# Start step and pace of the attention, Fourier and pair-preparation work interleaved with the prompt projection

A Trainium2 kernel in Tile, reviewed for correctness before it was run.

## The reference

~~~python
import math
import jax, jax.numpy as jnp
from jax import lax
import numpy as np
D_MODEL = 1024
BATCH = 1
SEQ = 512
DEPTH = 2
DEC_BATCH = 1
DEC_SEQ = 1024
PAST_LEN = 128
N_HEADS = 8
N_KV_HEADS = 2
HEAD_DIM = 64
ATT_WIDTH = N_HEADS * HEAD_DIM
KV_WIDTH = N_KV_HEADS * HEAD_DIM
WINDOW = 128
BLOCK = 128
ROPE_DIM = HEAD_DIM // 4
ROPE_THETA = 500000.0
F_GROUPS = 4
F_GROUP_DIM = 128
F_WIDTH = F_GROUPS * F_GROUP_DIM
PLE_DIM = 256
EPS = 1e-6
SPLITS = [ATT_WIDTH, KV_WIDTH, KV_WIDTH, ATT_WIDTH, F_WIDTH, F_WIDTH, D_MODEL, D_MODEL]
IN_WIDTH = sum(SPLITS)
SPLIT_IDX = list(np.cumsum(SPLITS)[:-1])
kernel_name = "hybrid_window_gqa_fnet_gated_encoder"
def rmsnorm(x, g):
    xf = x.astype(jnp.float32)
    y = xf * lax.rsqrt(jnp.mean(xf * xf, axis=-1, keepdims=True) + EPS)
    return (y * g.astype(jnp.float32)).astype(x.dtype)
def partial_rope(x, pos):
    half = ROPE_DIM // 2
    inv_freq = ROPE_THETA ** (-jnp.arange(0, ROPE_DIM, 2, dtype=jnp.float32) / ROPE_DIM)
    ang = pos.astype(jnp.float32)[:, None] * inv_freq[None, :]
    cos = jnp.cos(ang)[None, :, None, :].astype(x.dtype)
    sin = jnp.sin(ang)[None, :, None, :].astype(x.dtype)
    x1 = x[..., :half]
    x2 = x[..., half:ROPE_DIM]
    return jnp.concatenate([x1 * cos - x2 * sin, x2 * cos + x1 * sin, x[..., ROPE_DIM:]], axis=-1)
def band_attention(q, k, v, sink):
    B, S = q.shape[0], q.shape[1]
    nb = S // BLOCK
    R = N_HEADS // N_KV_HEADS
    qb = q.reshape(B, nb, BLOCK, N_KV_HEADS, R, HEAD_DIM)
    pad = ((0, 0), (BLOCK, BLOCK), (0, 0), (0, 0))
    kp = jnp.pad(k, pad).reshape(B, nb + 2, BLOCK, N_KV_HEADS, HEAD_DIM)
    vp = jnp.pad(v, pad).reshape(B, nb + 2, BLOCK, N_KV_HEADS, HEAD_DIM)
    kw = jnp.concatenate([kp[:, :-2], kp[:, 1:-1], kp[:, 2:]], axis=2)
    vw = jnp.concatenate([vp[:, :-2], vp[:, 1:-1], vp[:, 2:]], axis=2)
    s = jnp.einsum('bnqgrd,bnkgd->bngrqk', qb, kw).astype(jnp.float32) * (1.0 / math.sqrt(HEAD_DIM))
    qi = jnp.arange(BLOCK)[:, None]
    ki = jnp.arange(3 * BLOCK)[None, :]
    rel = ki - BLOCK - qi
    jpos = jnp.arange(nb)[:, None, None] * BLOCK + (ki - BLOCK)[None]
    valid = (jnp.abs(rel)[None] <= WINDOW) & (jpos >= 0) & (jpos < S)
    s = jnp.where(valid[None, :, None, None], s, -1e30)
    sk = sink.astype(jnp.float32).reshape(N_KV_HEADS, R)[None, None, :, :, None, None]
    m = jnp.maximum(jnp.max(s, axis=-1, keepdims=True), sk)
    e = jnp.exp(s - m)
    pr = (e / (jnp.sum(e, axis=-1, keepdims=True) + jnp.exp(sk - m))).astype(v.dtype)
    o = jnp.einsum('bngrqk,bnkgd->bnqgrd', pr, vw)
    return o.reshape(B, S, ATT_WIDTH)
def fourier_mix(u, w_fmix):
    B, S = u.shape[0], u.shape[1]
    ug = u.reshape(B, S, F_GROUPS, F_GROUP_DIM).astype(jnp.float32)
    f = jnp.real(jnp.fft.fft2(ug, axes=(1, 3), norm='ortho')).astype(u.dtype)
    y = jnp.einsum('bsgc,gcd->bsgd', f, w_fmix)
    return y.reshape(B, S, F_WIDTH)
def trunk(x, p, ln1, w_in, sink, w_fmix, w_ao, w_fo, w_out, w_pe, ln_pg, w_pg, ln_f):
    B, S, _ = x.shape
    pos = jnp.arange(S)
    h = x
    for i in range(DEPTH):
        hn = rmsnorm(h, ln1[i])
        z = hn @ w_in[i]
        q, k, v, ga, uf, gf, mga, mgf = jnp.split(z, SPLIT_IDX, axis=-1)
        q = partial_rope(q.reshape(B, S, N_HEADS, HEAD_DIM), pos)
        k = partial_rope(k.reshape(B, S, N_KV_HEADS, HEAD_DIM), pos)
        v = v.reshape(B, S, N_KV_HEADS, HEAD_DIM)
        a = band_attention(q, k, v, sink[i]) * jax.nn.silu(ga)
        f = fourier_mix(uf, w_fmix[i]) * jax.nn.silu(gf)
        merged = jax.nn.sigmoid(mga) * (a @ w_ao[i]) + jax.nn.sigmoid(mgf) * (f @ w_fo[i])
        h = h + merged @ w_out[i]
        gate = jax.nn.sigmoid(rmsnorm(h, ln_pg[i]) @ w_pg[i])
        h = h + (p[i].astype(h.dtype) @ w_pe[i]) * gate
    return rmsnorm(h, ln_f)
def setup_inputs(seed: int = 0) -> dict:
    key = jax.random.key(seed)
    ks = jax.random.split(key, 16)
    f32 = jnp.float32
    nrm = lambda k, shape, scale: jax.random.normal(k, shape, f32) * scale
    return {
        "x_prompt": nrm(ks[0], (BATCH, SEQ, D_MODEL), 1.0),
        "x_sample": nrm(ks[1], (DEC_BATCH, DEC_SEQ, D_MODEL), 1.0),
        "p_prompt": nrm(ks[2], (DEPTH, BATCH, SEQ, PLE_DIM), 1.0),
        "p_sample": nrm(ks[3], (DEPTH, DEC_BATCH, DEC_SEQ, PLE_DIM), 1.0),
        "ln1": 1.0 + nrm(ks[4], (DEPTH, D_MODEL), 0.01),
        "w_in": nrm(ks[5], (DEPTH, D_MODEL, IN_WIDTH), D_MODEL ** -0.5),
        "sink": nrm(ks[6], (DEPTH, N_HEADS), 0.5),
        "w_fmix": nrm(ks[7], (DEPTH, F_GROUPS, F_GROUP_DIM, F_GROUP_DIM), F_GROUP_DIM ** -0.5),
        "w_ao": nrm(ks[8], (DEPTH, ATT_WIDTH, D_MODEL), ATT_WIDTH ** -0.5),
        "w_fo": nrm(ks[9], (DEPTH, F_WIDTH, D_MODEL), F_WIDTH ** -0.5),
        "w_out": nrm(ks[10], (DEPTH, D_MODEL, D_MODEL), 0.5 * D_MODEL ** -0.5),
        "w_pe": nrm(ks[11], (DEPTH, PLE_DIM, D_MODEL), 0.5 * PLE_DIM ** -0.5),
        "ln_pg": 1.0 + nrm(ks[12], (DEPTH, D_MODEL), 0.01),
        "w_pg": nrm(ks[13], (DEPTH, D_MODEL, D_MODEL), D_MODEL ** -0.5),
        "ln_f": 1.0 + nrm(ks[14], (D_MODEL,), 0.01),
    }
def reference(x_prompt, x_sample, p_prompt, p_sample, ln1, w_in, sink, w_fmix, w_ao, w_fo,
              w_out, w_pe, ln_pg, w_pg, ln_f):
    y_prompt = trunk(x_prompt, p_prompt, ln1, w_in, sink, w_fmix, w_ao, w_fo, w_out, w_pe, ln_pg, w_pg, ln_f)
    y_sample = trunk(x_sample, p_sample, ln1, w_in, sink, w_fmix, w_ao, w_fo, w_out, w_pe, ln_pg, w_pg, ln_f)
    return (y_prompt, y_sample)
_drawn_inputs = setup_inputs
def setup_inputs(seed=0):
    import zlib
    import numpy as np
    out = dict(_drawn_inputs(seed))
    spreads = {}
    factors = {'ln1': 8.0, 'sink': 8.0, 'ln_pg': 8.0, 'ln_f': 5.745}
    for name, (base, spread) in spreads.items():
        noise = np.random.default_rng([zlib.crc32(name.encode()), seed]).standard_normal(out[name].shape)
        drawn = base * np.exp(spread * noise) if base else spread * noise
        out[name] = __import__('jax').numpy.asarray(drawn.astype(out[name].dtype))
    for name, factor in factors.items():
        out[name] = (out[name] * factor).astype(out[name].dtype)
    return out
~~~

## The kernel before

This version produced NaN or inf:

~~~text
NonfiniteError: gu0_88 has 49152 nan elements, 75%
~~~

~~~python
import math
from contextlib import ExitStack
import numpy as np
import concourse.bass as bass
import concourse.tile as tile
from concourse import mybir
from concourse._compat import with_exitstack
F32 = mybir.dt.float32
F32R = mybir.dt.float32r
I32 = mybir.dt.int32
AF = mybir.ActivationFunctionType
ALU = mybir.AluOpType
PSUM = bass.MemoryType.PSUM
DRAM = bass.MemoryType.DRAM
P = 128
D = 1024
KD = D // P
DEPTH = 2
T = 512
SEQS = ((0, 512, (0,)), (1, 1024, (1, 2)))
CHUNK_SEQ = (0, 1, 1)
CHUNK_POS = (0, 0, 512)
NCH = 3
EPS = 1e-6
MT_K, MT_V, MT_Q, MT_GA, MT_U, MT_GF, MT_G = 0, 1, 2, 6, 10, 14, 18
NMT = 34
PAIR = (1, 2)
BUFS = dict(act=45, scr=16, tiny=12, stat=20)
PS_BUFS = dict(mm=3, sc=2, o=1, misc=2)
@with_exitstack
def trunk(ctx: ExitStack, tc: tile.TileContext, x, p, w_in, w_af, w_out, w_pe, w_pg, w_fm,
          ln, sink, rope, ident, mask, dftc, tab0, tab1, alt, y):
    nc = tc.nc
    V, S, G, PE, SY = nc.vector, nc.scalar, nc.gpsimd, nc.tensor, nc.sync
    cpool = ctx.enter_context(tc.tile_pool(name="const", bufs=1))
    sb = ctx.enter_context(tc.tile_pool(name="sb", bufs=1))
    ps = ctx.enter_context(tc.tile_pool(name="ps", bufs=1, space=PSUM))
    dr = ctx.enter_context(tc.tile_pool(name="dr", bufs=1, space=DRAM))
    count, turn = [0], [0]
    def nm(s):
        count[0] += 1
        return f"{s}{count[0]}"
    def sbt(shape, dt, tag, bufs=None):
        return sb.tile(shape, dt, tag=tag, name=nm(tag), bufs=bufs or BUFS[tag])
    def scr():
        return sbt([P, T], F32, "scr")
    def big(shape, dt=F32):
        return sbt(shape, dt, "act")
    def pst(tag):
        return ps.tile([P, T], F32, tag=tag, name=nm(tag), bufs=PS_BUFS[tag])
    def any_ps():
        turn[0] += 1
        return pst(("mm", "sc", "mm", "sc", "mm", "o")[turn[0] % 6])
    def mm_ps():
        return pst("mm")
    def dram(shape, name):
        return dr.tile(shape, F32, tag=name, name=name)
    def f(t):
        return t.bitcast(F32)
    def hi_lo(hi, lo, src, lo_eng):
        S.copy(hi, src)
        lo_eng.tensor_tensor(lo, src, f(hi), op=ALU.subtract)
    def halves(src, lo_eng):
        t = big([P, 2, T], F32R)
        hi_lo(t[:, 0, :], t[:, 1, :], src, lo_eng)
        return t
    def mm3_steps(out, ws, xs, each):
        n = len(ws)
        for i, ((wh, wl), (xh, xl)) in enumerate(zip(ws, xs)):
            PE.matmul(out, wh, xh, start=i == 0, stop=False)
            PE.matmul(out, wh, xl, start=False, stop=False)
            PE.matmul(out, wl, xh, start=False, stop=i == n - 1)
            if (i + 1) % each == 0 and i + 1 < n:
                yield
    def mm3(out, ws, xs):
        for _ in mm3_steps(out, ws, xs, len(ws)):
            pass
    def const(src, shape, name):
        t = cpool.tile(shape, F32, tag=name, name=name)
        SY.dma_start(t, src)
        return t
    ln_sb = const(ln, [P, 5, KD], "ln_sb")
    mean_sb = cpool.tile([P, 1], F32, tag="mean_sb", name="mean_sb")
    V.memset(mean_sb, 1.0 / D)
    ident_sb = cpool.tile([P, P], F32, tag="ident_sb", name="ident_sb")
    mask_sb = cpool.tile([P, 3 * P], F32, tag="mask_sb", name="mask_sb")
    sink_sb = cpool.tile([P, DEPTH, 8], F32, tag="sink_sb", name="sink_sb")
    nsink_sb = cpool.tile([P, DEPTH, 8], F32, tag="nsink_sb", name="nsink_sb")
    dftc_sb = cpool.tile([P, 2, 2, P], F32R, tag="dftc_sb", name="dftc_sb")
    alt_sb = cpool.tile([P, 2], F32R, tag="alt_sb", name="alt_sb")
    def late_constants():
        SY.dma_start(mask_sb, mask)
        SY.dma_start(sink_sb, sink.partition_broadcast(P))
        V.tensor_scalar_mul(nsink_sb, sink_sb, -1.0)
        raw = big([P, 2, P])
        SY.dma_start(raw, dftc)
        hi_lo(dftc_sb[:, :, 0, :], dftc_sb[:, :, 1, :], raw, V)
        raw = big([P, 2])
        SY.dma_start(raw, alt)
        V.tensor_copy(alt_sb, raw)
    H = [dram([KD, P, T], f"h{c}") for c in range(NCH)]
    Q = [dram([P, 8, T], f"q{c}") for c in range(NCH)]
    K = [dram([P, 2, 2, s[1]], f"k{s[0]}") for s in SEQS]
    VV = [dram([s[1] // P, P, 2 * P], f"v{s[0]}") for s in SEQS]
    U = [dram([4, P, s[1]], f"u{s[0]}") for s in SEQS]
    GU = [dram([8, P, T], f"gu{c}") for c in range(NCH)]
    GT = [dram([2 * KD, P, T], f"gt{c}") for c in range(NCH)]
    FX = [dram([P, 8, T], f"fx{c}") for c in range(NCH)]
    CW = dram([P, 2, 2, 4 * P], "cw")
    TAB = [dram([P, 4, 2, s[1] // 512, s[1] // 4], f"tab{s[0]}") for s in SEQS]
    PL = [dram([KD, P, T], f"pl{c}") for c in range(NCH)]
    class Weights:
        def __init__(self, sources, engs):
            self.sources, self.engs, self.raw, self.w, self.at = sources, engs, {}, {}, 0
        def load(self, i):
            if i < len(self.sources):
                self.raw[i] = big([P, KD, P])
                for r in (slice(0, 4), slice(4, 8)):
                    SY.dma_start(self.raw[i][:, r], self.sources[i][:, r])
        def split(self, i):
            if i < len(self.sources):
                self.w[i] = []
                for r, eng in zip((slice(0, 4), slice(4, 8)), self.engs):
                    t = big([P, 2, 4, P], F32R)
                    hi_lo(t[:, 0], t[:, 1], self.raw[i][:, r], eng)
                    self.w[i] += [(t[:, 0, k, :], t[:, 1, k, :]) for k in range(4)]
        def start(self):
            self.load(0)
            self.load(1)
            self.split(0)
        def get(self):
            i = self.at
            self.at += 1
            self.load(i + 2)
            self.split(i + 1)
            return self.w.pop(i)
    class Pair:
        ORDER = ("A11", "S2", "S1", "S3", "A12", "A22", "S4")
        def __init__(self, sources):
            self.sources, self.a, self.w = sources, {}, {}
        def load(self, p):
            if 2 * p < len(self.sources):
                r0, r1 = big([P, KD, P]), big([P, KD, P])
                SY.dma_start(r0, self.sources[2 * p])
                SY.dma_start(r1, self.sources[2 * p + 1])
                self.a[p] = dict(A11=r0[:, :4], A12=r0[:, 4:], A21=r1[:, :4], A22=r1[:, 4:])
        def prepare(self, n):
            for b in range(len(self.w), min(n + 1, 7 * (len(self.sources) // 2))):
                p, i = divmod(b, 7)
                a, name = self.a[p], self.ORDER[i]
                if name == "S2":
                    a["S1"], a["S2"] = sbt([P, 4, P], F32, "scr"), sbt([P, 4, P], F32, "scr")
                    G.tensor_tensor(a["S1"], a["A21"], a["A22"], op=ALU.add)
                    G.tensor_tensor(a["S2"], a["S1"], a["A11"], op=ALU.subtract)
                elif name == "S3":
                    a["S3"] = sbt([P, 4, P], F32, "scr")
                    G.tensor_tensor(a["S3"], a["A11"], a["A21"], op=ALU.subtract)
                elif name == "S4":
                    a["S4"] = a["S2"]
                    G.tensor_tensor(a["S4"], a["A12"], a["S2"], op=ALU.subtract)
                t = big([P, 2, 4, P], F32R)
                hi_lo(t[:, 0], t[:, 1], a[name], V if i % 2 else G)
                self.w[b] = [(t[:, 0, k, :], t[:, 1, k, :]) for k in range(4)]
        def steps(self, p, x, finish, lead):
            a, b, c = pst("mm"), pst("mm"), pst("mm")
            def product(i, bank, xs, first):
                if i == 2:
                    self.load(p + 1)
                self.prepare(7 * p + i + lead)
                for k, ((wh, wl), (xh, xl)) in enumerate(zip(self.w[7 * p + i], x[xs])):
                    for n, (w, v) in enumerate(((wh, xh), (wh, xl), (wl, xh))):
                        PE.matmul(bank, w, v, start=first and k == 0 and n == 0, stop=k == 3 and n == 2,
                                  skip_group_check=True)
                    if k == 1:
                        yield
            yield from product(0, a, "B11", True)
            s1 = scr()
            S.copy(s1, a)
            yield
            yield from product(1, b, "T2", True)
            q = scr()
            V.tensor_tensor(q, b, s1, op=ALU.add)
            yield
            yield from product(2, c, "T1", True)
            yield
            yield from product(3, b, "T3", False)
            v = scr()
            V.tensor_tensor(v, b, s1, op=ALU.add)
            yield
            yield from product(4, a, "B21", False)
            finish(0, 0, a, False)
            V.tensor_tensor(v, c, v, op=ALU.add)
            finish(1, 1, v, True)
            yield
            yield from product(5, b, "T4", False)
            V.tensor_tensor(s1, b, s1, op=ALU.add)
            finish(1, 0, s1, True)
            yield
            yield from product(6, c, "B22", False)
            V.tensor_tensor(q, c, q, op=ALU.add)
            finish(0, 1, q, True)
            yield
    late = []
    def after(n, fn):
        late.append([n, fn])
    def tick():
        due = [e for e in late if e[0] <= 1]
        late[:] = [e for e in late if e[0] > 1]
        for e in late:
            e[0] -= 1
        for _, fn in due:
            fn()
    def split(h, gain, k):
        t = big([P, 2, T], F32R)
        g = ln_sb[:, gain, k : k + 1]
        S.activation(t[:, 0, :], h, AF.Copy, scale=g)
        V.scalar_tensor_tensor(t[:, 1, :], h, g, f(t[:, 0, :]), op0=ALU.mult, op1=ALU.subtract)
        return t[:, 0, :], t[:, 1, :]
    class Norm:
        def __init__(self):
            self.acc = None
        def add(self, h, eng=G):
            if self.acc is None:
                self.acc = scr()
                S.activation(self.acc, h, AF.Square)
            else:
                sq = scr()
                S.activation(sq, h, AF.Square)
                eng.tensor_tensor(self.acc, self.acc, sq, op=ALU.add)
        def stats(self):
            st = pst("misc")
            for j in range(4):
                PE.matmul(st[:, j : j + 1], self.acc[:, j * P : (j + 1) * P], mean_sb, start=True, stop=True)
            v, r, z = (sbt([P, 4], F32, "tiny") for _ in range(3))
            V.tensor_scalar(v, st[:, 0:4], EPS, None, op0=ALU.add)
            V.tensor_scalar(r.bitcast(I32), v.bitcast(I32), 1, None, op0=ALU.arith_shift_right)
            V.tensor_scalar(r.bitcast(I32), r.bitcast(I32), -1.0, float(0x5F3759DF), op0=ALU.mult, op1=ALU.add)
            for _ in range(3):
                V.scalar_tensor_tensor(z, r, -0.5, r, op0=ALU.mult, op1=ALU.mult)
                V.tensor_tensor(z, z, v, op=ALU.mult)
                V.scalar_tensor_tensor(r, z, 1.5, r, op0=ALU.add, op1=ALU.mult)
            self.r = r
        def scale(self):
            rb_ps, r = pst("misc"), self.r
            for j in range(4):
                PE.transpose(rb_ps[:, j * P : (j + 1) * P], r[:, j : j + 1].to_broadcast([P, P]), ident_sb)
            rb = scr()
            V.tensor_copy(rb, rb_ps)
            return rb
    def normed(h, k, gain, rb):
        V.scalar_tensor_tensor(h, h, ln_sb[:, gain, k : k + 1], rb, op0=ALU.mult, op1=ALU.mult)
    def two(t):
        return t[:, 0, :], t[:, 1, :]
    def pair_parts(x, b11, b12, b21, b22):
        t1, t2 = scr(), scr()
        x["B11"].append(two(halves(b11, V)))
        G.tensor_tensor(t1, b12, b11, op=ALU.subtract)
        G.tensor_tensor(t2, b22, t1, op=ALU.subtract)
        x["T2"].append(two(halves(t2, V)))
        x["T1"].append(two(halves(t1, V)))
        G.tensor_tensor(b12, b22, b12, op=ALU.subtract)
        x["T3"].append(two(halves(b12, V)))
        x["B21"].append(two(halves(b21, V)))
        G.tensor_tensor(b21, b21, t2, op=ALU.subtract)
        x["T4"].append(two(halves(b21, V)))
        x["B22"].append(two(halves(b22, V)))
    def pair_normed(x, gain, rbs, tile, rows):
        for k in rows:
            hs = [[tile(i, kk) for i in range(2)] for kk in (k, k + 4)]
            for j in range(2):
                for i in range(2):
                    normed(hs[j][i], k + 4 * j, gain, rbs[i])
            yield
            pair_parts(x, hs[0][0], hs[0][1], hs[1][0], hs[1][1])
            yield
    class Projection:
        def __init__(self, l, chunks):
            self.rope = {}
            for i in range(2):
                for c in chunks:
                    self.rope[c, i] = big([P, 2, T])
                    at = slice(CHUNK_POS[c], CHUNK_POS[c] + T)
                    SY.dma_start(self.rope[c, i], rope[i, :, :, at].rearrange("i p t -> p i t"))
        def roped(self, out, c, i):
            a, b = scr(), scr()
            V.tensor_tensor(a, out, self.rope[c, i][:, 0, :], op=ALU.mult)
            V.stream_shuffle(b, out, [j ^ 8 if i else j ^ 1 for j in range(32)])
            G.tensor_tensor(b, b, self.rope[c, i][:, 1, :], op=ALU.mult)
            V.tensor_tensor(a, a, b, op=ALU.add)
            return halves(a, V)
        def transposed(self, a, c):
            s, pos = CHUNK_SEQ[c], CHUNK_POS[c]
            tp = pst("misc")
            for j in range(4):
                PE.transpose(tp[:, j * P : (j + 1) * P], a[:, j * P : (j + 1) * P], ident_sb)
            t = big([P, 4, 4, 64], F32R)
            tv = tp.rearrange("p (j h d) -> p j h d", j=4, h=2)
            S.copy(t[:, :, 0:4:3, :], tv)
            V.tensor_tensor(t[:, :, 1:3, :], tv, f(t[:, :, 0:4:3, :]), op=ALU.subtract)
            SY.dma_start(VV[s][pos // P : pos // P + 4].rearrange("j p d -> p j d"),
                         f(t).rearrange("p j h d -> p j (h d)"))
        def finish(self, m, c, out, in_sbuf):
            s, pos = CHUNK_SEQ[c], CHUNK_POS[c]
            def copied():
                if in_sbuf:
                    return out
                a = scr()
                S.copy(a, out)
                return a
            if m == MT_K:
                t = self.roped(out, c, 0)
                for r in (0, 64):
                    for kv in range(2):
                        SY.dma_start(K[s][r : r + 64, kv, :, pos : pos + T], f(t)[64 * kv : 64 * kv + 64])
            elif m == MT_V:
                a = copied()
                after(1, lambda: self.transposed(a, c))
            elif m < MT_GA:
                t = self.roped(out, c, 1) if m == MT_Q else halves(out, V)
                for i in range(2):
                    r = 64 * i + 16 * (m - MT_Q)
                    SY.dma_start(Q[c][r : r + 16].rearrange("d h t -> (d h) t"), f(t)[:, i, :])
            elif MT_U <= m < MT_GF:
                SY.dma_start(U[s][m - MT_U, :, pos : pos + T], copied())
            elif m < MT_G:
                b = scr()
                S.activation(b, out, AF.Tanh, scale=0.5)
                V.scalar_tensor_tensor(b, b, 1.0, out, op0=ALU.add, op1=ALU.mult)
                SY.dma_start(GU[c][m - MT_GA if m < MT_U else 4 + m - MT_GF], b)
            else:
                a = out if in_sbuf else scr()
                S.activation(a, out, AF.Tanh, scale=0.5)
                SY.dma_start(GT[c][m - MT_G], a)
    def first_prompt(parts):
        us, n = [], Norm()
        for k in range(0, KD, 2):
            us.append(big([P, 2, T]))
            SY.dma_start(us[-1], x[0, k : k + 2].rearrange("k p t -> p k t"))
        yield
        for k in range(KD):
            n.add(us[k // 2][:, k % 2, :], V)
            yield
        n.stats()
        yield
        yield from prompt_normed(parts, 0, n, us)
    def prompt_normed(parts, l, n, hs):
        rb = n.scale()
        yield
        for k in range(KD):
            h = hs[k // 2][:, k % 2, :]
            normed(h, k, l, rb)
            parts.append(two(halves(h, V)))
            yield
    def project_prompt(l, parts, ws):
        p = Projection(l, (0,))
        for m in range(NMT):
            w, out = ws.get(), mm_ps()
            yield from mm3_steps(out, w, parts, 2)
            tick()
            p.finish(m, 0, out, False)
            yield
    def project_pair(l, x, ws):
        p = Projection(l, PAIR)
        for m in range(0, NMT, 2):
            for _ in ws.steps(m // 2, x, lambda i, j, out, sb: p.finish(m + i, PAIR[j], out, sb),
                              4 if m < MT_GA else 2):
                tick()
                yield
    def mixed(c, tiles, parts):
        for k in tiles:
            t = scr()
            SY.dma_start(t, FX[c][:, k, :])
            yield
            parts[c].append(two(halves(t, V)))
    def merge(l, chunks, parts, ws, bank, groups):
        last = l == DEPTH - 1
        merged = {c: [] for c in chunks}
        outs = {c: [] for c in chunks}
        for m in range(KD):
            w = ws.get()
            for c in chunks:
                ga, gf = scr(), scr()
                SY.dma_start(ga, GT[c][2 * m])
                SY.dma_start(gf, GT[c][2 * m + 1])
                ao, fo = bank(), bank()
                mm3(ao, w[:4], parts[c][:4])
                yield
                mm3(fo, w[4:], parts[c][4:])
                V.scalar_tensor_tensor(ga, ga, 1.0, ao, op0=ALU.add, op1=ALU.mult)
                V.scalar_tensor_tensor(gf, gf, 1.0, fo, op0=ALU.add, op1=ALU.mult)
                if len(chunks) == 1:
                    G.tensor_tensor(gf, ga, gf, op=ALU.add)
                    outs[c].append(two(halves(gf, V)))
                else:
                    if m % 2 == 0:
                        merged[c].append(big([P, 2, T]))
                    G.tensor_tensor(merged[c][-1][:, m % 2, :], ga, gf, op=ALU.add)
                yield
        if len(chunks) > 1:
            for c in chunks:
                outs[c] = [two(halves(merged[c][k // 2][:, k % 2, :], V)) for k in range(KD)]
        hs, norm, rb = {c: [] for c in chunks}, {c: Norm() for c in chunks}, {}
        for m in range(KD):
            w = ws.get()
            for c in chunks:
                out = bank()
                old = scr()
                SY.dma_start(old, x[c, m] if l == 0 else H[c][m])
                yield from mm3_steps(out, w, outs[c], 4)
                if m % 2 == 0:
                    hs[c].append(big([P, 2, T]))
                h = hs[c][-1][:, m % 2, :]
                V.scalar_tensor_tensor(h, out, 0.25, old, op0=ALU.mult, op1=ALU.add)
                norm[c].add(h)
                yield
        parts = {c: [split(hs[c][k // 2][:, k % 2, :], 2 + l, k) for k in range(KD)] for c in chunks}
        norm2, norm = norm, {c: Norm() for c in chunks}
        def finish(m, c, out):
            if m == 0:
                rb[c] = norm2[c].scale()
            pl, a = scr(), scr()
            SY.dma_start(pl, PL[c][m])
            V.tensor_tensor(a, out, rb[c], op=ALU.mult)
            S.activation(a, a, AF.Tanh, scale=0.5)
            V.scalar_tensor_tensor(a, a, 1.0, pl, op0=ALU.add, op1=ALU.mult)
            h = hs[c][m // 2][:, m % 2, :]
            V.scalar_tensor_tensor(h, a, 0.5, h, op0=ALU.mult, op1=ALU.add)
            norm[c].add(h, V if m > 3 else G)
            if not last:
                SY.dma_start(H[c][m], h)
        def result(c):
            norm[c].stats()
            r = norm[c].scale()
            for m in range(KD):
                o, h, g = scr(), hs[c][m // 2][:, m % 2, :], ln_sb[:, 4, m : m + 1]
                if m % 3 == 2:
                    S.activation(h, h, AF.Copy, scale=g)
                    G.tensor_tensor(o, h, r, op=ALU.mult)
                else:
                    V.scalar_tensor_tensor(o, h, g, r, op0=ALU.mult, op1=ALU.mult)
                SY.dma_start(y[c, m], o)
        for group in groups:
            for m in range(KD):
                w = ws.get()
                for c in group:
                    out = bank()
                    yield from mm3_steps(out, w, parts[c], 4)
                    tick()
                    if m == 0:
                        norm2[c].stats()
                        after(min(2, len(group)), lambda c=c, out=out: finish(0, c, out))
                    else:
                        finish(m, c, out)
                    yield
            if last:
                for c in group:
                    result(c)
        done.append((hs, norm))
    def embed(l):
        def load(c):
            raw = big([P, 2, T])
            SY.dma_start(raw, p[l, c].rearrange("k p t -> p k t"))
            return raw
        ws, raws = {}, []
        for k in range(2):
            raws.append(big([P, 2, T]))
            SY.dma_start(raws[-1], w_pe[l, k].rearrange("p (i d) -> p i d", i=2))
        raw = load(0)
        yield
        yield
        for k in range(2):
            for i in range(2):
                ws[k, i] = halves(raws[k][:, i, :], G)
        yield
        for c in range(NCH):
            ts = [halves(raw[:, k, :], V) for k in range(2)]
            parts = [(t[:, 0, :], t[:, 1, :]) for t in ts]
            yield
            for m in range(KD):
                if m == 4 and c + 1 < NCH:
                    raw = load(c + 1)
                o = slice(m % 4 * P, m % 4 * P + P)
                out = pst("mm")
                mm3(out, [(ws[k, m // 4][:, 0, o], ws[k, m // 4][:, 1, o]) for k in range(2)], parts)
                a = scr()
                S.copy(a, out)
                SY.dma_start(PL[c][m], a)
                yield
    def attention(l, chunks, slim):
        units = [(c, b, kv) for c in chunks for b in range(4) for kv in range(2)]
        blocks = {}
        lo, up = slice(0, 64), slice(64, 128)
        def window(c, b):
            qb, n_blocks = CHUNK_POS[c] // P + b, SEQS[CHUNK_SEQ[c]][1] // P
            return qb, max(qb - 1, 0), min(qb + 2, n_blocks)
        def load(u):
            c, b, kv = units[u]
            s, (qb, k0, k1) = CHUNK_SEQ[c], window(c, b)
            if kv == 0:
                blocks[c, b] = {}
            q = sbt([P, 4, P], F32R, "scr")
            SY.dma_start(f(q), Q[c][:, 4 * kv : 4 * kv + 4, b * P : (b + 1) * P])
            kw = big([P, 2, (k1 - k0) * P], F32R)
            SY.dma_start(f(kw), K[s][:, kv, :, k0 * P : k1 * P])
            blocks[c, b][kv] = dict(kw=kw, q=q)
            if kv == 0:
                vw = big([P, k1 - k0, 2 * P], F32R)
                SY.dma_start(f(vw), VV[s][k0:k1].rearrange("j p d -> p j d"))
                blocks[c, b]["vw"] = vw
        def scores(u):
            c, b, kv = units[u]
            qb, k0, k1 = window(c, b)
            W = (k1 - k0) * P
            msk = mask_sb[:, (k0 - qb + 1) * P : (k1 - qb + 1) * P]
            q, kw = blocks[c, b][kv]["q"], blocks[c, b][kv]["kw"]
            mx, nmx, rs, es, rd = (sbt([P, 4], F32, "stat") for _ in range(5))
            probs = []
            for i in range(4):
                head = 4 * kv + i
                sc = pst("sc")
                for j in range(2):
                    PE.matmul(sc[:, :W], q[:, i, :], kw[:, j, :], start=j == 0, stop=j == 1)
                if i % 2 == 0:
                    t = big([P, 2, W])
                pr, e = t[:, i % 2, :], slice(i, i + 1)
                probs.append(pr)
                V.tensor_tensor_reduce(out=pr, in0=sc[:, :W], in1=msk, scale=1.0, scalar=-3.0e38,
                                       op0=ALU.add, op1=ALU.max, accum_out=mx[:, e])
                V.scalar_tensor_tensor(nmx[:, e], mx[:, e], -0.125, nsink_sb[:, l, head : head + 1],
                                       op0=ALU.mult, op1=ALU.min)
                S.activation(pr, pr, AF.Exp, bias=nmx[:, e], scale=0.125, accum_out=rs[:, e])
                if i % 2:
                    yield
            V.tensor_tensor(es, sink_sb[:, l, 4 * kv : 4 * kv + 4], nmx, op=ALU.add)
            S.activation(es, es, AF.Exp)
            V.tensor_tensor(rd, rs, es, op=ALU.add)
            V.reciprocal(rd, rd)
            for i, pr in enumerate(probs):
                S.activation(pr, pr, AF.Copy, scale=rd[:, i : i + 1])
            blocks[c, b][kv]["probs"] = probs
        def values(u):
            c, b, kv = units[u]
            _, k0, k1 = window(c, b)
            nk, vw, probs = k1 - k0, blocks[c, b]["vw"], blocks[c, b][kv]["probs"]
            o = pst("o")
            if kv == 0:
                gate, a2 = scr(), scr()
                SY.dma_start(gate.rearrange("p (i t) -> p i t", i=4),
                             GU[c][0:4, :, b * P : (b + 1) * P].rearrange("i p t -> p i t"))
                blocks[c, b].update(gate=gate, a2=a2)
            gate, a2 = blocks[c, b]["gate"], blocks[c, b]["a2"]
            ts = []
            for kt in range(nk + 1):
                if kt < nk:
                    tp = pst("misc")
                    for i in range(4):
                        PE.transpose(tp[:, i * P : (i + 1) * P], probs[i][:, kt * P : (kt + 1) * P], ident_sb)
                    ts.append(halves(tp, V))
                    yield
                if kt:
                    for j in range(2):
                        PE.matmul(o, vw[:, kt - 1, kv * P : (kv + 1) * P], ts[kt - 1][:, j, :],
                                  start=kt == 1 and j == 0, stop=kt == nk and j == 1)
                    yield
            yield
            a, (main, rest) = scr(), ((lo, up), (up, lo))[kv]
            S.copy(a[main, :], o[rest, :])
            V.tensor_tensor(a2[main, :], o[main, :], a[main, :], op=ALU.add)
            if kv == 1:
                yield
                G.tensor_tensor(a2, a2, gate, op=ALU.mult)
                SY.dma_start(FX[c][:, 0:4, b * P : (b + 1) * P], a2.rearrange("p (i t) -> p i t", i=4))
        load(0)
        yield
        if slim:
            for u in range(len(units)):
                yield from scores(u)
                if u + 1 < len(units):
                    load(u + 1)
                for _ in range(4):
                    yield
                yield from values(u)
            return
        for u in range(len(units)):
            if u + 1 < len(units):
                load(u + 1)
            yield from scores(u)
            if u:
                yield from values(u - 1)
        yield
        yield from values(len(units) - 1)
    def fourier(l, s):
        n_tok, chunks = SEQS[s][1], SEQS[s][2]
        half, quart = n_tok // 2, n_tok // 4
        n = n_tok // 512
        norm, tabs = 1.0 / math.sqrt(n_tok * P), (tab0, tab1)
        def load(g):
            u = big([P, n_tok])
            SY.dma_start(u, U[s][g])
            return u
        def fold(u):
            uf = big([P, 2, half])
            G.tensor_tensor(uf[:, 0, 1:half], u[:, 1:half], u[:, n_tok - 1 : half : -1], op=ALU.add)
            V.tensor_tensor(uf[:, 1, 1:half], u[:, 1:half], u[:, n_tok - 1 : half : -1], op=ALU.subtract)
            V.tensor_copy(uf[:, 0, 0:1], u[:, 0:1])
            V.memset(uf[:, 1, 0:1], 0.0)
            us = []
            for i in range(2):
                t = big([P, 2, half], F32R)
                hi_lo(t[:, 0, :], t[:, 1, :], uf[:, i, :], V)
                us.append((t[:, 0, :], t[:, 1, :]))
            um = sbt([P, 2, 2], F32R, "tiny")
            S.copy(um[:, 0, :], u[:, half : half + 2])
            V.tensor_tensor(um[:, 1, :], u[:, half : half + 2], f(um[:, 0, :]), op=ALU.subtract)
            return us, um
        cw = [big([P, 2, 4 * P], F32R) for _ in range(2)]
        if s == 0:
            wraw = big([P, 4 * P])
            SY.dma_start(wraw.rearrange("p (g d) -> p g d", g=4), w_fm[l])
        else:
            for i in range(2):
                SY.dma_start(f(cw[i]), CW[:, i])
        u = load(0)
        if s == 0:
            t = big([P, 4, 2, n, quart], F32R)
            tab = [t[:, i] for i in range(4)]
        else:
            tab = [big([P, 2, n, quart], F32R) for _ in range(4)]
        if l == 0:
            raws = [big([P, 2, n, quart]) for _ in range(2)]
            for i, raw in enumerate(raws):
                SY.dma_start(raw, tabs[s][:, 2 * i : 2 * i + 2])
        else:
            for i in range(4):
                SY.dma_start(f(tab[i]), TAB[s][:, i])
        yield
        yield
        folded = fold(u)
        if s == 0:
            wt = halves(wraw, V)
            for i in range(2):
                pm = pst("misc")
                mm3(pm, [(dftc_sb[:, i, 0, :], dftc_sb[:, i, 1, :])], [(wt[:, 0, :], wt[:, 1, :])])
                hi_lo(cw[i][:, 0, :], cw[i][:, 1, :], pm, V)
                SY.dma_start(CW[:, i], f(cw[i]))
                yield
        if l == 0:
            for i in range(4):
                hi_lo(tab[i][:, 0], tab[i][:, 1], raws[i // 2][:, i % 2], G)
                SY.dma_start(TAB[s][:, i], f(tab[i]))
        yield
        for g in range(4):
            gs = slice(g * P, (g + 1) * P)
            us, um = folded
            if g < 3:
                u = load(g + 1)
            ab = []
            for i in range(2):
                a = scr()[:, : 2 * n * P]
                for par in range(2):
                    pm = pst(("misc", "o", "misc")[(2 * i + par) % 3])
                    for t in range(n):
                        j, lo = 2 * t * P, 2 * t * P + par
                        uh, ul = (z[:, lo : lo + 2 * P - 1 : 2] for z in us[i])
                        PE.matmul(pm[:, j : j + 2 * P], uh, cw[i][:, :, gs], start=True, stop=False)
                        PE.matmul(pm[:, j : j + P], ul, cw[i][:, 0, gs], start=False, stop=True)
                    pv = pm[:, : 2 * n * P].rearrange("p (t h d) -> p t h d", t=n, h=2)
                    av = a[:, par * n * P : (par + 1) * n * P].rearrange("p (t d) -> p t d", t=n)
                    S.copy(av, pv[:, :, 1])
                    V.tensor_tensor(av, av, pv[:, :, 0], op=ALU.add)
                yield
                t = big([P, 2, 2 * n * P], F32R)
                hi_lo(t[:, 0, :], t[:, 1, :], a, V)
                ab.append(t)
                yield
            pm = pst("o")
            mm3(pm[:, 0:2], [(cw[0][:, 0, gs], cw[0][:, 1, gs])], [(um[:, 0, :], um[:, 1, :])])
            am = sbt([P, 2], F32, "tiny")
            V.tensor_scalar_mul(am[:, 0:1], pm[:, 0:1], norm)
            V.tensor_scalar_mul(am[:, 1:2], pm[:, 0:1], -norm)
            yield
            gus = []
            for c in chunks:
                gus.append(scr())
                SY.dma_start(gus[-1], GU[c][4 + g])
            if g < 3:
                folded = fold(u)
            yield
            acc = [pst("sc"), pst("sc"), pst("misc"), pst("misc")]
            for i in range(4):
                a, par = ab[i // 2], i % 2
                wx = [(a[:, 0, (par * n + t) * P :][:, :P], a[:, 1, (par * n + t) * P :][:, :P]) for t in range(n)]
                mm3(acc[i][:, :quart], wx, [(tab[i][:, 0, t, :], tab[i][:, 1, t, :]) for t in range(n)])
                if i == 0:
                    for t in range(n):
                        for j in range(2):
                            PE.matmul(acc[0][:, quart : quart + 2], wx[t][j], alt_sb,
                                      start=t == 0 and j == 0, stop=t == n - 1 and j == 1)
                yield
            po_sb = big([P, 3, quart + 1])
            pe_sb, s1, s2 = (po_sb[:, i, :] for i in range(3))
            qo_sb = big([P, 3, quart])
            qe_sb, t1, t2 = (qo_sb[:, i, :] for i in range(3))
            S.activation(pe_sb[:, 0:quart:2], acc[0][:, 0:quart:2], AF.Identity, bias=am[:, 0:1])
            S.activation(pe_sb[:, quart:], acc[0][:, quart : quart + 1], AF.Identity, bias=am[:, 0:1], scale=norm)
            S.activation(pe_sb[:, 1::2], acc[0][:, 1:quart:2], AF.Identity, bias=am[:, 1:2])
            S.copy(qe_sb, acc[2][:, :quart])
            V.tensor_tensor(s1[:, :quart], pe_sb[:, :quart], acc[1][:, :quart], op=ALU.add)
            V.tensor_tensor(s2[:, :quart], pe_sb[:, :quart], acc[1][:, :quart], op=ALU.subtract)
            V.tensor_copy(s1[:, quart:], pe_sb[:, quart:])
            V.tensor_tensor(t1, qe_sb, acc[3][:, :quart], op=ALU.add)
            V.tensor_tensor(t2, qe_sb, acc[3][:, :quart], op=ALU.subtract)
            o = big([P, n_tok])
            V.tensor_copy(o[:, 0:1], s1[:, 0:1])
            V.tensor_tensor(o[:, 1 : quart + 1], s1[:, 1:], t1, op=ALU.subtract)
            G.tensor_tensor(o[:, 3 * quart :], s1[:, quart:0:-1], t1[:, ::-1], op=ALU.add)
            V.tensor_tensor(o[:, quart + 1 : half], s2[:, quart - 1 : 0 : -1], t2[:, quart - 2 :: -1], op=ALU.add)
            V.tensor_copy(o[:, half : half + 1], s2[:, 0:1])
            G.tensor_tensor(o[:, half + 1 : 3 * quart], s2[:, 1:quart], t2[:, : quart - 1], op=ALU.subtract)
            yield
            for i, c in enumerate(chunks):
                gu = gus[i]
                oc = o[:, i * T : (i + 1) * T]
                G.tensor_tensor(gu, gu, oc, op=ALU.mult)
                SY.dma_start(FX[c][:, 4 + g, :], gu)
            yield
    def chain(*gens):
        for g in gens:
            yield from g
    def run(main, others):
        n, due = 0, 0.0
        aux, start, rate = others.pop(0) if others else (iter(()), 0, 0.0)
        for _ in main:
            n += 1
            if others and n == others[0][1]:
                for _ in aux:
                    pass
                aux, start, rate = others.pop(0)
            if n >= start:
                due += rate
                while due >= 1.0:
                    due -= 1.0
                    next(aux, None)
        for _ in aux:
            pass
    done = []
    def first_pair(xs):
        us, ns = {}, [Norm(), Norm()]
        for k in range(0, KD, 2):
            for i, c in enumerate(PAIR):
                u = big([P, 2, T])
                SY.dma_start(u, x[c, k : k + 2].rearrange("k p t -> p k t"))
                us[i, k], us[i, k + 1] = u[:, 0, :], u[:, 1, :]
        yield
        for k in range(KD):
            for i in range(2):
                ns[i].add(us[i, k], V if (k + i) % 2 else G)
            yield
        yield from pair_scaled(xs, 0, ns, lambda i, k: us[i, k])
    def pair_scaled(xs, l, ns, tile):
        for n in ns:
            n.stats()
        yield
        rbs.extend(n.scale() for n in ns)
        yield
        tiles.append(tile)
    def pair_made(xs, l):
        yield from pair_normed(xs, l, rbs, tiles[-1], range(3))
    def streams(l):
        last = l == DEPTH - 1
        tail = [w_af[l, m] for m in range(KD)] + [w_out[l, m] for m in range(KD)]
        gate = [w_pg[l, m] for m in range(KD)]
        return tail + gate + tail + (gate + gate if last else gate)
    def w_ins(l):
        return [w_in[l, m] for m in range(NMT)]
    SY.dma_start(ident_sb, ident)
    parts, tiles, rbs = [], [], []
    first = first_prompt(parts)
    run(embed(0), [(first, 1, 0.7)])
    late_constants()
    ws = Weights(w_ins(0), (G, V))
    ws.start()
    for l in range(DEPTH):
        last = l == DEPTH - 1
        xs = {n: [] for n in ("B11", "T2", "T1", "T3", "B21", "T4", "B22")}
        rbs.clear()
        if l == 0:
            make = first_pair(xs)
        else:
            make = pair_scaled(xs, l, [norm[c] for c in PAIR], lambda i, k: hs[PAIR[i]][k // 2][:, k % 2, :])
        run(project_prompt(l, parts, ws), [
            (make, 2, 0.35),
            (chain(attention(l, (0,), False), fourier(l, 0), pair_made(xs, l)), 4 * MT_U - 12, 1.7),
        ])
        for _ in pair_normed(xs, l, rbs, tiles[-1], range(3, 4)):
            pass
        pairs = Pair(w_ins(l))
        pairs.load(0)
        pairs.prepare(3)
        ws = Weights(streams(l) + ([] if last else w_ins(l + 1)), (G, G))
        fx = {c: [] for c in range(NCH)}
        run(project_pair(l, xs, pairs), [
            (attention(l, PAIR, True), 14 * 5, 1.4),
        ])
        ws.start()
        for _ in mixed(0, range(8), fx):
            pass
        run(merge(l, (0,), fx, ws, mm_ps, ((0,),)), [
            (chain(fourier(l, 1), mixed(1, range(8), fx), mixed(2, range(8), fx)), 1, 1.4),
        ])
        hs, norm = done.pop()
        parts = []
        aux = []
        if not last:
            norm[0].stats()
            aux = [(prompt_normed(parts, l + 1, norm[0], hs[0]), 2 * 2 * KD, 0.4)]
            run(embed(l + 1), [])
        run(merge(l, PAIR, fx, ws, any_ps, ((1,), (2,)) if last else (PAIR,)), aux)
        hs, norm = done.pop()
def _constants():
    f32 = np.float32
    inv = (f32(500000.0) ** (-np.arange(0, 16, 2, dtype=f32) / f32(16))).astype(f32)
    ang = np.arange(1024, dtype=f32)[:, None] * inv[None, :]
    cos, sin = np.cos(ang.astype(np.float64)).T, np.sin(ang.astype(np.float64)).T
    rope = np.zeros((2, 2, P, 1024), np.float64)
    rope[:, 0] = 1.0
    for r in range(16):
        sign = 1.0 if r % 2 else -1.0
        for rows, j in (((r, 64 + r), 0), (slice(8 * r, 8 * r + 8), 1)):
            rope[j, 0, rows], rope[j, 1, rows] = cos[r // 2], sign * sin[r // 2]
    i = np.arange(P)
    mask = np.zeros((P, 3, P), f32)
    mask[:, 0] = np.where(i[None, :] >= i[:, None], 0.0, -1e30)
    mask[:, 2] = np.where(i[None, :] <= i[:, None], 0.0, -1e30)
    def cs(a, n, scale):
        a = a % n
        w = 2.0 * np.pi * a / n
        c = np.where((4 * a) % n == 0, np.round(np.cos(w)), np.cos(w))
        s = np.where((4 * a) % n == 0, np.round(np.sin(w)), np.sin(w))
        return c * scale, s * scale
    dftc = np.stack(cs(np.outer(i, i), P, 1.0), 1).astype(f32)
    def table(n_tok):
        n, quart = n_tok // 512, n_tok // 4
        out = np.zeros((P, 4, n, quart), np.float64)
        scale = 1.0 / math.sqrt(n_tok * P)
        for par in range(2):
            for t in range(n):
                j = 2 * (t * P + i) + par
                out[:, par, t] = cs(np.outer(j, np.arange(quart)), n_tok, scale)[0]
                out[:, 2 + par, t] = cs(np.outer(j, np.arange(1, quart + 1)), n_tok, scale)[1]
        return out.astype(f32)
    alt = np.stack([np.where(i % 2 == 0, 1.0, -1.0), np.zeros(P)], 1)
    return dict(
        rope=rope.astype(f32), ident=np.eye(P, dtype=f32), mask=mask.reshape(P, 3 * P), dftc=dftc,
        tab0=table(512), tab1=table(1024), alt=alt.astype(f32),
    )
def _columns():
    heads = [h for i in range(4) for h in (i, 4 + i)]
    perm = np.concatenate([np.arange(h * 64, h * 64 + 64) for h in heads])
    q, k, v, ga, uf, gf, mga, mgf = (int(z) for z in np.cumsum([0, 512, 128, 128, 512, 512, 512, 1024]))
    r = np.arange
    order = np.concatenate([np.arange(16).reshape(2, 8).T.ravel(), np.arange(16, 64)])
    k_cols = np.concatenate([k + order, k + 64 + order])
    q_cols = q + (order[:, None] + 64 * r(8)[None, :]).ravel()
    cols = [k_cols, v + r(128), q_cols, ga + perm, uf + r(512), gf + r(512)]
    for m in range(8):
        cols += [mga + m * 128 + r(128), mgf + m * 128 + r(128)]
    return np.concatenate(cols), perm
def kernel(**inputs):
    import concourse.bacc as bacc
    from concourse.bass_utils import run_bass_kernel_spmd
    a = {k: np.asarray(v) for k, v in inputs.items()}
    cols, perm = _columns()
    def chunks(prompt, sample):
        t = np.concatenate([prompt, sample], axis=-2)
        t = t.reshape(*t.shape[:-2], NCH, T, t.shape[-1] // P, P)
        return np.ascontiguousarray(np.moveaxis(t, -3, -1))
    def tiles(w):
        d, k, m = w.shape
        return np.ascontiguousarray(w.reshape(d, k // P, P, m // P, P).transpose(0, 3, 2, 1, 4))
    arrays = dict(
        x=chunks(a["x_prompt"][0], a["x_sample"][0]),
        p=chunks(a["p_prompt"][:, 0], a["p_sample"][:, 0]),
        w_in=tiles(a["w_in"][:, :, cols]),
        w_af=tiles(np.concatenate([a["w_ao"][:, perm], a["w_fo"]], axis=1)),
        w_out=tiles(a["w_out"]), w_pe=a["w_pe"].reshape(DEPTH, 2, P, D), w_pg=tiles(a["w_pg"]),
        w_fm=np.ascontiguousarray(a["w_fmix"].transpose(0, 2, 1, 3)),
        ln=np.ascontiguousarray(np.stack([a["ln1"][0], a["ln1"][1], a["ln_pg"][0], a["ln_pg"][1], a["ln_f"]])
                                .reshape(5, KD, P).transpose(2, 0, 1)),
        sink=a["sink"],
        **_constants(),
    )
    nc = bacc.Bacc("TRN2", target_bir_lowering=False, num_devices=1, dynamic_dma_scratch_size=256)
    args = {}
    for name, v in arrays.items():
        args[name] = nc.dram_tensor(f"in_{name}", v.shape, mybir.dt.from_np(v.dtype), kind="ExternalInput").ap()
    args["y"] = nc.dram_tensor("out_y", (NCH, KD, P, T), F32, kind="ExternalOutput").ap()
    with tile.TileContext(nc) as tc:
        trunk(tc, **args)
    r = run_bass_kernel_spmd(nc, [{f"in_{k}": v for k, v in arrays.items()}], core_ids=[0])
    out = np.asarray(r.results[0]["out_y"])
    out = np.ascontiguousarray(np.moveaxis(out, -1, 1)).reshape(NCH * T, D)
    return out[None, :T], out[None, T:]
~~~

## The change

The prompt chunk's attention, Fourier mixing and first three rows of pair operands are emitted between the steps of `project_prompt`, so that other engines work while TensorE streams the projection. The new schedule starts that chain at step `4 * MT_U`, after the K, V, Q and attention-gate columns have been projected and stored to DRAM. The rate rises from 1.7 to 1.8 auxiliary steps per main step, so the chain still ends well inside the projection.

~~~diff
--- before.py
+++ after.py
@@ -789,9 +789,9 @@
         else:
             make = pair_scaled(xs, l, [norm[c] for c in PAIR], lambda i, k: hs[PAIR[i]][k // 2][:, k % 2, :])
         run(project_prompt(l, parts, ws), [
             (make, 2, 0.35),
-            (chain(attention(l, (0,), False), fourier(l, 0), pair_made(xs, l)), 4 * MT_U - 12, 1.7),
+            (chain(attention(l, (0,), False), fourier(l, 0), pair_made(xs, l)), 4 * MT_U, 1.8),
         ])
         for _ in pair_normed(xs, l, rbs, tiles[-1], range(3, 4)):
             pass
         pairs = Pair(w_ins(l))
~~~

## The check

The check is the build for the chip, then a run in the instruction-level simulator with its race detector on. The run must end, and the outputs must be finite and agree with the reference within bounds. The ways it can end:

A. it passes
B. a data race: two accesses to the same memory (SBUF, PSUM or DRAM) that nothing orders, a PSUM bank conflict among them
C. a semaphore race: a wait that different increments can meet, or an increment or clear that is not ordered with a wait and can change what the wait sees
D. deadlock or hang: instructions wait on each other for ever, whether the build finds the cycle, the simulator stops, or the run times out
E. NaN or inf turns up in an output or on the way
F. wrong values: finite, but they differ from the reference by more than the check allows
G. a read of memory that was never written or still holds another tile's data, or an access out of bounds
H. the build refuses the kernel: no space, an operand or instruction that the hardware rules do not allow, or a check of the builder such as low-precision accumulation
I. the chip stops the program with an error

## The review, before the run

**The reported NaN.** `values` reads `GU[c][0:4, :, b * P : (b + 1) * P]`, which is 4·128·128 = 65536 elements. 75% of them were NaN, so three of the four gate tiles were unwritten.
- `project_prompt` yields four times per m: three inside `mm3_steps(out, w, parts, 2)` and one after `finish`.
- The old start, 28, comes just after m=6, the first gate tile. The first gate read follows five auxiliary steps later, near n=31, so one of four tiles was written.
- The new start, 40, is the yield after `finish(9)`, so gate tiles m=6..9 are all stored.
- K (m=0), the delayed V transpose (tick of m=2) and Q (m=2..5) are also earlier. This read is now safe.

**Later reads in the chain.**
- Attention on chunk 0 yields 70 times: 16 in scores, 52 in values, 2 single. `fourier(l, 0)` therefore begins near n=79.
- U is complete at n=56 and the `GU[0][4:8]` tiles at n=72. Safe.
- Fourier takes 53 steps and `pair_made` 6, so the chain ends near n=112 of 136. `run` drains any remainder.
- `attention(l, PAIR, True)` starts at 70 = 14·5, after m=9 of the pair projection. Safe.

**Slots, in program order.**
- `act` baseline is 8 parts, 8 pair tiles and at most 6 weight tiles, 22 in all. Attention adds about 9 and Fourier about 10.
- `pair_made` peaks at 8+6+21+4 = 39 of 45.
- `scr` stays near 9 of 16. `stat` needs 5 of 20.
- `make` needs 12 steps and finishes around n=36, or is drained at 40.
- First writes of one tag follow code order, so these counts rule out a slot deadlock.

**PSUM.**
- The projection holds only `mm`. Its single `misc` use (V) is over by n=12, before Fourier holds two `misc` banks.
- Each Strassen bank has one `start`; later products accumulate on set bits, and the reads between are ordered by Tile.
- In `fourier`, a later `start` clears bits only of column groups that are already finished.

**Layouts and numerics.** The Q/K row order, rope pairs, hi/lo V columns, Winograd signs and the 0.25 and 0.5 factors all agree with the reference.

**Least trusted place: the `PL` buffers.** `PL = [dram([KD, P, T], f"pl{c}") for c in range(NCH)]` has one buffer per chunk and none per layer. `embed(l)` writes every chunk through `SY.dma_start(PL[c][m], a)`. Emission order at l=0 is:
1. `run(embed(0), ...)` writes layer 0 for chunks 0, 1, 2.
2. `merge(0, (0,), ...)` reads only `PL[0]`.
3. `run(embed(l + 1), [])` overwrites `PL[0]`, `PL[1]` and `PL[2]` with layer 1.
4. `run(merge(l, PAIR, ...), aux)` reads `PL[1]` and `PL[2]` in `finish`.

Tile orders conflicting accesses by program order, so step 4 correctly waits for step 3. It receives `p[1] @ w_pe[1]` where `p[0] @ w_pe[0]` is required. No race or NaN results; the sample sequence simply uses the wrong layer's embedding. Layer 0's data for chunks 1 and 2 is never read. The prompt is unaffected.

**Size of the error.**
- The embedding term has rms about 0.33, so swapping it shifts h by about 0.47 against roughly 18, or 2.5%.
- In layer 1, q and k have a spread near 8, so logits have a spread near 64 and move by about 2.
- The nearly one-hot softmax then picks other keys for a noticeable share of queries, and `y_sample` is off by several percent or more. The three-pass hi/lo splits suggest the bounds are much tighter than that.

The old run stopped at the gate read in layer 0, so it says nothing about this later region.

Chances: A 11%, B 2%, C 1%, D 3%, E 2%, F 77%, G 2%, H 2%, I 0%.

Forecast: F

## The result

The version gave wrong values.

~~~text
output 0 (1, 512, 1024): relative error 2.871e-05 (under 2e-2 is asked for); farthest at (0, 236, 994): 9.811500549316406 for 9.814967155456543
output 1 (1, 1024, 1024): relative error 1.457e-01 (under 2e-2 is asked for); farthest at (0, 130, 138): -6.594400882720947 for -16.566238403320312
~~~

## The repair

A later version passed the same check. Against the failing version:

~~~diff
--- before.py
+++ after.py
@@ -108,7 +108,7 @@
     FX = [dram([P, 8, T], f"fx{c}") for c in range(NCH)]
     CW = dram([P, 2, 2, 4 * P], "cw")
     TAB = [dram([P, 4, 2, s[1] // 512, s[1] // 4], f"tab{s[0]}") for s in SEQS]
-    PL = [dram([KD, P, T], f"pl{c}") for c in range(NCH)]
+    PL = [[dram([KD, P, T], f"pl{l}{c}") for c in range(NCH)] for l in range(DEPTH)]
     class Weights:
         def __init__(self, sources, engs):
             self.sources, self.engs, self.raw, self.w, self.at = sources, engs, {}, {}, 0
@@ -419,7 +419,7 @@
             if m == 0:
                 rb[c] = norm2[c].scale()
             pl, a = scr(), scr()
-            SY.dma_start(pl, PL[c][m])
+            SY.dma_start(pl, PL[l][c][m])
             V.tensor_tensor(a, out, rb[c], op=ALU.mult)
             S.activation(a, a, AF.Tanh, scale=0.5)
             V.scalar_tensor_tensor(a, a, 1.0, pl, op0=ALU.add, op1=ALU.mult)
@@ -484,7 +484,7 @@
                 mm3(out, [(ws[k, m // 4][:, 0, o], ws[k, m // 4][:, 1, o]) for k in range(2)], parts)
                 a = scr()
                 S.copy(a, out)
-                SY.dma_start(PL[c][m], a)
+                SY.dma_start(PL[l][c][m], a)
                 yield
     def attention(l, chunks, slim):
         units = [(c, b, kv) for c in chunks for b in range(4) for kv in range(2)]
~~~

## Which parts matter

Each of these was run through the same check:

- only the part of the repair at lines 111 to 111 (from `PL = [dram([KD, P, T], f"pl{c}") for c in range(NCH)]`) of the failing version: was refused by the build ("AssertionError: in_.size() = 65536, out.size() = 524288 in_.shape = (128, 512), out.shape = (8, 128, 512) /   line 899, in kernel: trunk(tc, **args) /   line 779, in trunk: run(embed(0), [(first, 1, 0.7)])")
- only the part of the repair at lines 422 to 422 (from `SY.dma_start(pl, PL[c][m])`) of the failing version: was refused by the build ("AssertionError: in_.size() = 512, out.size() = 65536 in_.shape = (512,), out.shape = (128, 512) /   line 448, in merge: tick() /   line 212, in tick: fn()")
- only the part of the repair at lines 487 to 487 (from `SY.dma_start(PL[c][m], a)`) of the failing version: was refused by the build ("AssertionError: in_.size() = 65536, out.size() = 512 in_.shape = (128, 512), out.shape = (512,) /   line 899, in kernel: trunk(tc, **args) /   line 779, in trunk: run(embed(0), [(first, 1, 0.7)])")
- the repair without its part at lines 111 to 111 (from `PL = [dram([KD, P, T], f"pl{c}") for c in range(NCH)]`) of the failing version: was refused by the build ("AssertionError: in_.size() = 65536, out.size() = 512 in_.shape = (128, 512), out.shape = (512,) /   line 899, in kernel: trunk(tc, **args) /   line 779, in trunk: run(embed(0), [(first, 1, 0.7)])")
- the repair without its part at lines 422 to 422 (from `SY.dma_start(pl, PL[c][m])`) of the failing version: was refused by the build ("AssertionError: in_.size() = 524288, out.size() = 65536 in_.shape = (8, 128, 512), out.shape = (128, 512) /   line 448, in merge: tick() /   line 212, in tick: fn()")
- the repair without its part at lines 487 to 487 (from `SY.dma_start(PL[c][m], a)`) of the failing version: was refused by the build ("AssertionError: in_.size() = 65536, out.size() = 524288 in_.shape = (128, 512), out.shape = (8, 128, 512) /   line 899, in kernel: trunk(tc, **args) /   line 779, in trunk: run(embed(0), [(first, 1, 0.7)])")

## Why

**The fault.** `PL = [dram([KD, P, T], f"pl{c}") for c in range(NCH)]` holds one DRAM buffer per chunk, shared by both layers. `embed(l)` fills all three chunks with `SY.dma_start(PL[c][m], a)`. The merge's `finish` reads one back with `SY.dma_start(pl, PL[c][m])`. Neither index contains the layer.

**Order of events, in code order.**
1. `run(embed(0), [(first, 1, 0.7)])` writes layer 0's products to `PL[0]`, `PL[1]` and `PL[2]`.
2. At l=0, the merge over `(0,)` reads `PL[0]`. The prompt gets layer 0's data, as it should.
3. `run(embed(l + 1), [])` writes layer 1's products over all three buffers.
4. At l=0, the merge over `PAIR` reads `PL[1]` and `PL[2]`. It gets `p[1] @ w_pe[1]` where the reference has `p[0] @ w_pe[0]`.
5. At l=1, both merges read layer 1's products, which is right.

Layer 0's products for chunks 1 and 2 are therefore written and never read. Tile keeps the program order of conflicting accesses, so step 4 waits for step 3. Every access is ordered and initialised, which is why no race or NaN is reported.

**The tool message.** The prompt never meets the stale order, and output 0 shows a relative error of 2.871e-05. The sample sequence is chunks 1 and 2, and output 1 shows 1.457e-01 against 2e-2. One output at rounding level and one badly off is the pattern these five steps predict.

**The printed change.** The new start step and rate did not introduce this fault; the older version has the same `PL` lines. The older run stopped on `gu0_88 has 49152 nan elements, 75%`. That is three of the four gate tiles in a 65536-element read. Start `4 * MT_U` is step 40, the yield after the gate tile m=9 is issued for storing, so the read now finds all four. The finite outputs agree with that reading. Clearing that stop let the run reach the comparison.

**The repair.** It gives `PL` a layer index: one allocation line, the reader in `finish` and the writer in `embed`. Step 3 then writes `PL[1]` and step 4 reads `PL[0]`, so the sample sequence gets layer 0's data. This cures the cause; it hides nothing from the check. The new name `f"pl{l}{c}"` gives each layer's buffer a tag of its own, because `dram` uses the name as the tag.

All three lines are needed together. Each line alone, and each pair without the third, was refused by the build with a size mismatch between `in_` and `out`. Those refusals come from mixing one index layout with the other. They show that the lines depend on each other, but say nothing about the numbers. No line of the repair is idle.

A smaller change might be to move `run(embed(l + 1), [])` after the `PAIR` merge of the same layer (not run).

**Not settled.** No run divides the 1.457e-01 between the direct shift in the residual and its growth through layer 1's attention and gates. The large miss at (0, 130, 138) fits such growth but does not prove it.

## On a chip

Yes: a chip would read the same wrong layer's products into the sample output, and nothing in this fault would raise an error. This rests on the code: the overwrite is an ordered DMA that comes before the read in program order, so it depends neither on timing nor on any strictness of the simulator. It was not run on a chip.

## The review in hindsight

The review named the fault and chose the right letter. The deciding step was to list every writer and reader of `PL` across the layer loop and find `run(embed(l + 1), [])` ahead of the `PAIR` merge that still needs layer 0. It also predicted that the prompt would be unaffected, and output 0 bears that out. Treating the earlier NaN stop as no evidence about later regions was sound.

One step was weaker than it reads. "The three-pass hi/lo splits suggest the bounds are much tighter than that" inferred the check's bound from the kernel's precision. The bound is 2e-2, while the review put the direct shift at about 2.5%. On that figure the direct shift alone would have been only a little over the bound. The verdict therefore leaned on the amplification through layer 1, which the review estimated only as "several percent or more"; the measured error was 1.457e-01.

## What to carry to other kernels

When a loop over layers prepares the next layer's data ahead of time, list each buffer's writers and readers in emission order, and check that the last reader of the old contents precedes the first writer of the new. Automatic ordering carries out the program order of conflicting accesses faithfully, so an overwrite placed too early can give finite wrong values and no race report. After a change that removes an early stop, read the regions that the earlier run never reached. An output that is right beside one that is wrong suggests looking first at what the two do not share, the order of their reads and writes included.
